# A change to a kernel

A Trainium2 kernel in raw Bass. Each change is traced through the code before it is run; then its result is given, and at the end why.

## The inputs

From the reference program:

~~~python
D_MODEL = 1024
BATCH = 1
SEQ = 256
DEPTH = 2
N_MEM = 256
EPS = 1e-6
Q_BLOCK = 128
FFN_DIM = 2816
A_HEADS = 4
A_Q_LORA = 384
A_KV_LORA = 256
A_NOPE = 128
A_ROPE = 64
A_V = 128
ROPE_BASE = 10000.0
B_HEADS = 4
B_HEAD_DIM = 128
B_WIDTH = B_HEADS * B_HEAD_DIM
B_CONV = 4
B_CHUNK = 128
C_HEADS = 8
C_Q_LORA = 384
C_KV_LORA = 256
C_NOPE = 128
C_V = 128
IDX_HEADS = 8
IDX_DIM = 64
TOPK_MAX = 256
X_HEADS = 4
X_HEAD_DIM = 128
AB_IN = A_Q_LORA + A_KV_LORA + A_ROPE + 3 * B_WIDTH
AB_SPLITS = (A_Q_LORA, A_Q_LORA + A_KV_LORA, A_Q_LORA + A_KV_LORA + A_ROPE,
             A_Q_LORA + A_KV_LORA + A_ROPE + B_WIDTH, A_Q_LORA + A_KV_LORA + A_ROPE + 2 * B_WIDTH)
AB_MIX = A_HEADS * A_V + B_WIDTH
C_IN = C_Q_LORA + C_KV_LORA + IDX_HEADS * IDX_DIM + IDX_DIM + IDX_HEADS
C_SPLITS = (C_Q_LORA, C_Q_LORA + C_KV_LORA, C_Q_LORA + C_KV_LORA + IDX_HEADS * IDX_DIM,
            C_Q_LORA + C_KV_LORA + IDX_HEADS * IDX_DIM + IDX_DIM)
N_EVEN = (DEPTH + 1) // 2
~~~

The reference program's inputs, by name, type and shape:

~~~text
x: float32 [1, 256, 1024]
mem: float32 [1, 256, 1024]
positions: int32 [1, 256]
norm_g: float32 [2, 8, 1024]
mem_norm_g: float32 [2, 1024]
ffn_w_gate: float32 [2, 2, 1024, 2816]
ffn_w_up: float32 [2, 2, 1024, 2816]
ffn_w_down: float32 [2, 2, 2816, 1024]
xa_wq: float32 [2, 1024, 512]
xa_wk: float32 [2, 1024, 512]
xa_wv: float32 [2, 1024, 512]
xa_wo: float32 [2, 512, 1024]
ab_w_in: float32 [1, 1024, 2240]
ab_w_out: float32 [1, 1024, 1024]
mla_cq_g: float32 [1, 384]
mla_ckv_g: float32 [1, 256]
mla_w_uq: float32 [1, 384, 768]
mla_w_ukv: float32 [1, 256, 1024]
ml_conv_w: float32 [1, 4, 512]
ml_conv_b: float32 [1, 512]
ml_wq: float32 [1, 4, 128, 128]
ml_wk: float32 [1, 4, 128, 128]
ml_w_gates: float32 [1, 1536, 8]
ml_b_gates: float32 [1, 8]
ml_gn_g: float32 [1, 512]
ml_skip: float32 [1, 512]
c_w_in: float32 [1, 1024, 1224]
c_w_out: float32 [1, 1024, 1024]
c_cq_g: float32 [1, 384]
c_ckv_g: float32 [1, 256]
c_w_uq: float32 [1, 384, 1024]
c_w_uk: float32 [1, 8, 256, 128]
c_w_uv: float32 [1, 8, 256, 128]
~~~

## The kernel

This version passes the check below. Parts that the changes do not touch are left out, as marked.

~~~python
import numpy as np
import concourse.bass as bass
from concourse import mybir
from contextlib import ExitStack
F32, F32R, I32 = mybir.dt.float32, mybir.dt.float32r, mybir.dt.int32
ALU, ACT, AX = mybir.AluOpType, mybir.ActivationFunctionType, mybir.AxisListType
P = 128
TOK, D, L = 256, 1024, 2
NT, KT = TOK // P, D // P
FF = 2816
PAIRS = FF // (2 * P)
EPS = 1e-6
# ... lines 13 to 30 left out
def weight_chunks(A):
# ... lines 32 to 36 left out
    def fill(s):
        if s in FILL:
            n, l, i = FILL[s][1], int(FILL[s][2]), int(FILL[s][4])
            add(FILL[s], A[f'xa_w{n}'][l, i])
# ... lines 41 to 68 left out
    add("og.0", cols(w, *AB_COLS[7][1:]))
    add("ua", cols(A['mla_w_uq'][0], 4 * HD, 4 * (HD + ROPE)),
        *(A[n][0].rearrange("h p n -> p h n") for n in ('ml_wq', 'ml_wk')), split=False)
    add("og.1", cols(w, *AB_COLS[8][1:]))
    rows("abo", A['ab_w_out'][0])
# ... lines 74 to 88 left out
AB_COLS = [("ab.0", 0, 256), ("ab.1", 256, 512), ("ab.2", 512, 704), ("xm.0", 704, 960), ("xm.1", 960, 1216),
           ("vm.0", 1216, 1472), ("vm.1", 1472, 1728), ("og.0", 1728, 1984), ("og.1", 1984, 2240)]
# ... lines 91 to 95 left out
UNITS += [("xa1", t, i) for t in range(NT) for i in range(2)]
FILL = {3: (0, 0), 4: (0, 1), 5: (1, 0), 6: (1, 1), 7: (2, 0)}
DSA_SPLITS = {1: "co.1", 3: "co.2", 5: "co.3"}
FILL = {1: "xk0.0", 2: "xk0.1", 3: "xk1.0", 4: "xk1.1", 6: "xv1.0"}
XA_FILL = [["xv0.0", "xv0.1"], ["xv1.1"]]
def key_tiles(u):
    kind, t, _ = UNITS[u]
    return NT if kind[:2] == "xa" else t + 1
def units_of(key):
    return [u for u, unit in enumerate(UNITS) if unit[0] == key]
def bank_uses():
    out = []
    def fill(s):
        if s in FILL:
            out.append(FILL[s])
    def ffn(s):
        fill(s)
        out.extend(f"{w}{s}.{p}{j}" for p in range(PAIRS) for w in "GU" for j in "ab")
    def names(text):
        out.extend(text.split())
    def cross(l, s):
        u = units_of(f"xa{l}")
        fill(s)
        xv = XA_FILL[l]
        out.extend([f"xq{l}.0", f"xq{l}.1", f"score{u[0]}", f"score{u[1]}"] +
                   [f"score{u[2]}", xv[0], f"pT{u[0]}"] +
                   xv[1:] + [f"pT{u[1]}", f"score{u[3]}", f"pv{u[0]}", f"pv{u[1]}",
                    f"pT{u[2]}", f"pT{u[3]}", f"pv{u[2]}", f"pv{u[3]}"])
    ffn(0)
    out.insert(out.index(f"G0.{PAIRS - 1}a"), "mrow")
# ... lines 126 to 132 stand in the diff
    ffn(4)
    fill(5)
    names("c.0 c.1 c.2 qi.0 kiT qi.1")
    out.extend(SPARSE.format(*units_of("dsa")).split())
    cross(1, 6)
    ffn(7)
    return out
RELEVANCE = [(0, 0), (0, 1), (1, 0), (1, 1), (0, 2), (0, 3), (1, 2), (1, 3)]
SPARSE = """
    rel0.0 rel0.1 rel1.0 rel1.1 ccqT.0 ccqT.1 cckvT rel0.2 rel0.3 cuq.0.0 rel1.2 rel1.3 cuk.0 cuq.0.1
    score{0} cuk.1 cuv.0.0 score{1} cuq.1.0 pT{0} cuk.2 cuv.1.0 pv{0} score{2} pT{1} cuq.1.1 cuk.3 pv{1} cuv.0.1
    score{3} pT{2} cuv.1.1 pv{2} score{4} pT{3} pv{3} score{5} pT{4} score{6} pv{4} pT{5} score{7} pv{5} pT{6}
    pv{6} pT{7} pv{7}"""
NORMS = ["pre0", "m", "post0", "pre1", "cq", "ckv", "post1", "pre2", "post2", "pre3", "post3", "pre4", "post4",
         "pre5", "ccq", "cckv", "post5", "pre6", "post6", "pre7", "post7"]
NORM_WIDTH = {"cq": QL, "ccq": QL, "ckv": KVL, "cckv": KVL}
FFNS = {0: 0, 3: 1, 4: 2, 7: 3}
RAW_INPUT = (0, 2, 3, 4, 5, 6, 7)
CROSSES = (2, 6)
LAST_USE = {"ua": "mk.1", "uqn": "uqn.1", "ukv": "v.1", "ca": "cuq.1.1", "cb": "cuv.1.1"}
UNSPLIT = ("ua", "ca", "cb")
IN_STAGE = {"xm.0": 1, "xv0.1": 2, "xv1.1": 6}
PAIRED = {"vm.0": "vm.1", "xv0.0": "xv0.1"}
RESIDENT = {"uqr": ("ua", 0), "mwq": ("ua", 1), "mwk": ("ua", 2), "cuq.0": ("ca", 0), "cuq.1": ("ca", 1), "cuk_0": ("ca", 2), "cuk_1": ("cb", 0), "cuv_0": ("cb", 1),
            "cuv_1": ("cb", 2)}
def build(nc, A, out):
    ctx = ExitStack()
    with ctx:
        def sb(name, shape, dt=F32):
            return ctx.enter_context(nc.sbuf_tensor(name, shape, dt))
# ... lines 163 to 176 left out
        KTs = sb("KTs", [P, 8, TOK])
# ... lines 178 to 258 left out
        scT = vmT.rearrange("p h n -> p (h n)").rearrange("p (t h n) -> p t h n", t=NT, h=4)
        sq = flat(V[:, 1, :, :]).rearrange("p (g n) -> p g n", g=8)
        state = flat(mkT)[:, 0:520].rearrange("p (h n) -> p h n", h=4)
# ... lines 262 to 268 left out
        C = {c[0]: n for n, c in enumerate(chunks)}
# ... lines 270 to 287 left out
        split_hi = sem("split_hi")
        memory_hi_half = sem("memory_hi_half")
# ... lines 290 to 353 left out
        def full(name):
            n = T[name]
            return bank_full[n % BANKS], n // BANKS + 1
# ... lines 357 to 403 left out
        def used(c):
# ... lines 405 to 407 left out
            return full(name + "b" if name[0] in "GU" else PAIRED.get(name, LAST_USE.get(name, name)))
# ... lines 409 to 426 left out
        def query_scale(u):
            kind, t, _ = UNITS[u]
            n = norm_no[f"pre{CROSSES[int(kind[2])]}"]
            return rstd[:, n, t:t + 1]
        LAST = {s: C[f"D{s}.{PAIRS - 1}"] for s in FFNS}
        LAST.update({1: C["abo.3"], 2: C["xo0.1"], 5: C["co.3"], 6: C["xo1.1"]})
# ... lines 433 to 438 left out
        def _(sp):
# ... lines 440 to 451 left out
            def load(c, src=None, i=0):
                if slot_before[c]:
                    sp.wait_ge(split_lo, slot_before[c] + 3 * TURN * i)
                if chunks[c][0] in ("D3.0", "D7.0"):
                    sp.wait_ge(*full(f"score{units_of('xa0' if chunks[c][0] == 'D3.0' else 'xa1')[3]}"))
# ... lines 457 to 505 left out
            while c < len(chunks):
# ... lines 507 to 509 left out
                else:
# ... lines 511 to 513 left out
                    elif name != "cb":
# ... lines 515 to 526 left out
        def _(pool):
# ... lines 528 to 539 left out
            def rms(name, t):
# ... lines 541 to 543 left out
                f = 4.0 if post and sub in FFNS else float(HD) if name[:3] == "pre" and sub in CROSSES else 1.0
# ... lines 545 to 579 left out
            for s in range(SUBS):
# ... lines 581 to 584 left out
                elif s in FFNS:
                    pool.wait_ge(g_lo_done, FFNS[s] * PAIRS + 2)
                else:
                    pool.wait_ge(prob_done, units_of(f"xa{CROSSES.index(s)}")[0] + 1)
# ... lines 589 to 610 left out
        def _(pe):
# ... lines 612 to 643 left out
            def token_terms_by_part(c, o, t, gate=None):
                k_, n = size(c)
                pe.wait_ge(split_hi, n_split[c])
# ... lines 647 to 664 left out
            def first_features(name, s):
                c = C[name]
                pe.wait_ge(split_hi, n_split[c])
# ... lines 668 to 690 left out
            def first_gate(name, s):
                c = C[name]
                pe.wait_ge(split_hi, n_split[c])
# ... lines 694 to 750 left out
            def first_up(name):
# ... lines 752 to 754 left out
                pe.wait_ge(split_hi, n_split[c])
# ... lines 756 to 766 left out
            def gate_or_up(name, i=0):
# ... lines 768 to 770 left out
                pe.wait_ge(split_hi, n_split[c] + 3 * TURN * i)
# ... lines 772 to 783 left out
            def gate_and_up(gate, up, i=0):
                outs = []
                for name in (gate, up):
                    c = C[name]
                    hi = w_hi[:, c % RING, :].rearrange("p (k n) -> p k n", k=KT)
                    pe.wait_ge(split_hi, n_split[c] + 3 * TURN * i)
# ... lines 790 to 838 left out
            def fill(s, half, out_=None):
                if s not in FILL:
                    return
                name = FILL[s]
# ... lines 843 to 901 left out
            def down_by_part(c, a_hi, a_lo):
                k_, n = size(c)
                hi, lo = (w[:, c % RING, 0:k_ * n].rearrange("p (k n) -> p k n", k=k_) for w in (w_hi, w_lo))
                pe.wait_ge(split_hi, n_split[c])
# ... lines 906 to 926 left out
            def down_0_by_part(c, a_hi, a_lo, final):
                k_, n = size(c)
                hi, lo = (w[:, c % RING, 0:k_ * n].rearrange("p (k n) -> p k n", k=k_) for w in (w_hi, w_lo))
                pe.wait_ge(split_hi, n_split[c])
# ... lines 931 to 942 left out
            def last_downs_1(pair, s, first=False, ready=None):
                for half in range(2):
                    for n, (c, a_hi, a_lo) in enumerate(pair):
# ... lines 946 to 953 left out
                        elif final:
# ... lines 955 to 974 left out
            def ffn(s):
# ... lines 976 to 1001 left out
                if s == 0:
                    g0, u0 = C["G0.0"], C["U0.0"]
                    n = len(STEPS)
                    by_steps("G0.0", STEPS, [(first_h_lo, q + 1) for q in range(n)],
                             [(first_w_hi, q + 1) for q in range(n - 1)] + [(split_hi, n_split[g0])],
                             [(first_w_lo, q + 1) for q in range(n - 1)] + [(split_lo, n_split[g0])])
                    by_steps("U0.0", [(0, 4), (4, 8)], [None, None], [(up_hi, 1), (split_hi, n_split[u0])],
                             [(up_lo, 1), (split_lo, n_split[u0])])
                elif s == 7:
# ... lines 1011 to 1088 left out
            def cross(l, s):
                u0, u1, u2, u3 = units_of(f"xa{l}")
# ... lines 1091 to 1112 left out
                scores(u3)
# ... lines 1114 to 1120 left out
                def third_values():
                    prob_transposes(u3)
                    values(u2)
                last_downs_0(pair, True, ready=lambda: ready(f"pv{u1}"), between=third_values)
                values(u3)
                ready(f"pv{u2}")
                last_downs_1(pair, s, True, ready=lambda: ready(f"pv{u3}"))
# ... lines 1128 to 1204 left out
            out_ = take("gT")
            for k, f in enumerate(feats):
                q = 32 * (k % 4)
                last = nc.tensor.matmul(out_[q:q + 32, 0:TOK], w_gates[:, k, :], f, start=(k < 4), stop=(k >= 8))
            filled("gT", last)
            for name in ("uqn.0", "uqn.1", "kT.0", "kT.1", "rT.0", "rT.1"):
                ready(name)
            scores(0)
            scores(1)
            ready("gT")
            out_ = take("gates")
            for t in range(NT):
                last = nc.tensor.matmul(out_[:, 8 * t:8 * t + 8], gT[:, P * t:P * (t + 1)], gate_pick[:, 0:8],
                                        start=True, stop=True)
            filled("gates", last)
            feature_major("og.0", h_hi, h_lo)
            prob_transposes(0)
            prob_transposes(1)
            pe.wait_ge(lf_done, 1)
            lf = small[:, 2:4, 0:4]
            up("cum", [(slice(0, 4), [(upper[:, :], lf[:, 0, :])]), (slice(4, 8), [(upper[:, :], lf[:, 1, :])]),
                       (slice(8, 12), [(ones[:, :], lf[:, 0, :])])])
            scores(2)
            scores(3)
            pe.wait_ge(gate_rows, 1)
            for t in range(NT):
                transposes(f"arow.{t}", [small[:, 10 + t, h:h + 1].to_broadcast([P, P]) for h in range(4)])
            feature_major("og.1", h_hi, h_lo)
            ready("v.0")
# ... lines 1234 to 1248 stand in the diff
                ready(f"S.{t}")
                transposes(f"scT.{t}", [sc[:, t, h, :] for h in range(4)])
            ready("state.0")
            ready("state.1")
            for i in range(2):
                up(f"qc.{i}", [(slice(256 * j, 256 * j + HD + 2),
                                [(mqT[:, 2 * i + j, P:2 * P], state[:, 2 * i + j, :])]) for j in range(2)])
            def numerators(t):
                ready(f"scT.{t}")
                for i in range(2):
                    up(f"num{t}.{i}", [(slice(256 * j, 256 * j + HD + 2),
                                              [(scT[:, t, 2 * i + j, :], vaug[:, t, 2 * i + j, :])])
                                             for j in range(2)])
            numerators(0)
            numerators(1)
            ready("pv3")
            down_rows("abo", 0, True)
            rows = (h_hi[:, 2:4], h_lo[:, 2:4], False, False)
            down_tile(C["abo.1"], 0, *rows)
            for i in range(2):
                pe.wait_ge(hn_done, i + 1)
                transposes(f"hnT.{i}", [hh[:, 4 * t + 2 * i + j, :] for j in range(2) for t in range(NT)])
            down_tile(C["abo.1"], 1, *rows).then_inc(down_done, 1)
            pe.wait_ge(out_f, 1)
            (c0, *a0), (c1, *a1) = last_rows("abo", 4)
            down_tile(c0, 0, *a0, False, False)
            pe.wait_ge(out_f, 2)
            down_0_by_part(c1, *a1, True).then_inc(y0_full, 1)
            last_downs_1(last_rows("abo", 4), 1)
# ... lines 1278 to 1328 left out
            def output_rows(i, t):
# ... lines 1330 to 1337 left out
                elif i == 3:
# ... lines 1339 to 1391 left out
            ffn(7)
            assert next(order, None) is None
        @block.scalar
        def _(act):
            done = [0]
            nxt = [0]
            def link(ins):
                done[0] += 1
                ins.then_inc(act_chain, 1)
                act.wait_ge(act_chain, done[0])
            def hi_half(c, i=0):
                k, n = size(c)
                act.wait_ge(*landed(c, i))
                name = chunks[c][0]
                if not isinstance(i, int) and name[0] == "G":
                    act.wait_ge(down_done, n_down[c + 2] - 2 + TURN * i)
                elif c >= RING:
                    s, v = used(c - RING)
                    act.wait_ge(s, v + (0 if s is down_done else 4 * TURN // BANKS) * i)
                if name[:2] in ("xk", "xv"):
                    for j in range(KT):
                        o = slice(n * j, n * (j + 1))
                        ins = nc.scalar.activation(w_hi[:, c % RING, o], raw_at(c)[:, o], ACT.Copy,
                                                   scale=mem_gain(name, j))
                    ins.then_inc(split_hi, 1)
                    return
                nc.scalar.activation(w_hi[:, c % RING, 0:k * n], raw_at(c)[:, 0:k * n], ACT.Copy)\
                    .then_inc(split_hi, 1)
            def split_to(c):
                while nxt[0] <= min(c, len(chunks) - 1):
# ... lines 1422 to 1437 stand in the diff
                    .then_inc(freed[name][0], 1)
            def square(name, t, src, half=0, unread=junk):
                before = squares[name] - (2 if half == 0 and name[:4] == "post" else 1)
                if before:
                    act.wait_ge(square_done[t], before)
                n = norm_no[name]
                nc.scalar.activation(unread[:, t, 0:src.shape[-1]], src, ACT.Square, accum_out=ss[:, n, t, half:half + 1])\
                    .then_inc(square_done[t], 1)
            def input_hi(s, t, halves=(0, 1)):
                for k in [4 * half + j for half in halves for j in range(4)]:
                    if quarters(s, t) and k % 2 == 0:
                        act.wait_ge(turned[t], 2 * (s - 1) + pieces_before(s) + k // 2 + 1)
                    elif k % 4 == 0:
                        act.wait_ge(turned[t], 2 * (s - 1) + (pieces_before(s) if t else 0) + k // 4 + 1)
                    ins = nc.scalar.activation(h_hi[:, k, P * t:P * (t + 1)], turned_at(s, t, k), ACT.Copy,
                                               scale=gain(s, k))
                    if k % 4 == 3 or quarters(s, t) and k % 2:
                        ins.then_inc(h_hi_done, 1)
            def square_half(s, last, t, half):
                act.wait_ge(*output_rows(s, t, half))
                square(f"post{s}", t, y[:, t, 512 * half:512 * (half + 1)], half)
            def boundary(s, last):
                fill = s + 1 in FILL
                split_to(last + 1)
                if s not in CROSSES and s != 5:
                    square_half(s, last, 0, 0)
                    square_half(s, last, 0, 1)
                if s + 1 == SUBS:
                    square_half(s, last, 1, 0)
                    square_half(s, last, 1, 1)
                elif s + 1 not in RAW_INPUT:
# ... lines 1469 to 1471 left out
                    square_half(s, last, 1, 0)
                    square_half(s, last, 1, 1)
# ... lines 1474 to 1477 left out
                    if fill:
                        evacuate_memory(FILL[s + 1])
                    input_hi(s + 1, 1)
                else:
                    if fill or s == 6:
                        split_to(last + 2)
                    square_half(s, last, 1, 0)
                    if s == 3:
                        square_half(s, last, 1, 1)
                    input_hi(s + 1, 0, [0])
                    if s + 1 in MIXERS:
                        input_hi(s + 1, 0, [1])
                        square_half(s, last, 1, 1)
                        split_to(last + 2)
                    elif s == 6:
                        input_hi(s + 1, 0, [1])
                        square_half(s, last, 1, 1)
                    else:
                        if s != 3:
                            square_half(s, last, 1, 1)
# ... lines 1498 to 1505 left out
                    if fill:
                        evacuate_memory(FILL[s + 1])
# ... lines 1508 to 1586 left out
            def output_hi(u):
                kind, t, pair = UNITS[u]
                act.wait_ge(*full(f"pv{u}"))
                nc.scalar.activation(h_hi[:, 2 * pair:2 * pair + 2, P * t:P * (t + 1)],
                                     bank(f"pv{u}")[:, 0:2 * P].rearrange("p (h n) -> p h n", h=2), ACT.Copy)\
                    .then_inc(o_hi_done, 1)
            def evacuate_memory(name):
# ... lines 1594 to 1596 left out
                elif name[2] == "0":
                    assert C["xv0.0"] % RING < C["xv0.1"] % RING
                    evacuate(name, XV[:, i, :])
                else:
                    evacuate(name, XV[:, :, 256 * i:256 * (i + 1)], bank(name).rearrange("p (t n) -> p t n", t=NT))
            def cross(l, s):
                u0, u1, u2, u3 = units_of(f"xa{l}")
                xv = XA_FILL[l]
                split_to(C[xv[0]])
                evacuate(f"xq{l}.0", QT[:, 0:2, :].rearrange("p h n -> p (h n)"))
                split_to(C[xv[0]] + 1)
                evacuate(f"xq{l}.1", QT[:, 2:4, :].rearrange("p h n -> p (h n)"))
                exps(u0)
                exps(u1)
                split_to(C[xv[0]] + 2)
                if l:
                    prob_copy(u0)
                    exps(u2)
                    evacuate_memory(xv[0])
                    prob_copy(u1)
                else:
                    evacuate_memory(xv[0])
                    prob_copy(u0)
                    exps(u2)
                split_to(C[f"xo{l}.1"])
                for name in xv[1:]:
                    evacuate_memory(name)
                if not l:
                    prob_copy(u1)
                output_hi(u0)
                output_hi(u1)
                prob_copy(u2)
# ... lines 1629 to 1645 stand in the diff
                for k in range(k0, k1):
                    nc.scalar.activation(h_hi[:, k, :], first_x(n, k), ACT.Copy, scale=first_gain[:, k:k + 1])\
                        .then_inc(first_h_hi, 1)
                nc.scalar.activation(w_hi[:, 0, TOK * k0:TOK * k1], first_w(n), ACT.Copy)\
                    .then_inc(split_hi if k1 == KT else first_w_hi, 1)
            for half in range(2):
                act.wait_ge(*(landed(1) if half else (first_up_load, 16)))
                o = slice(CH // 2 * half, CH // 2 * (half + 1))
                nc.scalar.activation(w_hi[:, 1, o], raw_at(1)[:, o], ACT.Copy).then_inc(split_hi if half else up_hi, 1)
            nxt[0] = 2
            split_to(2)
            for t in range(NT):
                act.wait_ge(x_load[t], 16)
                square("pre0", t, x[:, t, :])
            split_to(3)
            ffn(0)
            for i, (name, c0, c1) in enumerate(AB_COLS[:3]):
                split_to(C[name] + 2)
                lo, hi = 256 * i, min(c1, QL + KVL)
                src = bank(name).rearrange("p (t n) -> p t n", t=NT)
                act.wait_ge(*full(name))
                if c1 > hi:
                    nc.scalar.activation(rin[:, :, 4, :], src[:, :, hi - c0:c1 - c0], ACT.Copy)
                nc.scalar.activation(lat[:, :, lo:hi], src[:, :, lo - c0:hi - c0], ACT.Copy)\
                    .then_inc(freed[name][0], 1)
                if i == 0:
                    act.wait_ge(sin_args, 1)
                    nc.scalar.activation(ang[:, 2:4].rearrange("p a t n -> p (a t n)"),
                                         ang[:, 0:2].rearrange("p a t n -> p (a t n)"), ACT.Sin).then_inc(sin_done, 1)
            act.wait_ge(*freed["ab.1"])
# ... lines 1676 to 1684 left out
            def mlstm_values(i):
                act.wait_ge(*full(f"vm.{i}"))
# ... lines 1687 to 1693 left out
            for name, k in (("cqT.0", 0), ("cqT.1", 2), ("ckvT", 3)):
                n = 1 if name == "cqT.1" else 2
                act.wait_ge(*full(name))
# ... lines 1697 to 1708 left out
            split_to(C["og.0"])
# ... lines 1710 to 1712 left out
            split_to(C["og.1"])
            for t in range(NT):
                evacuate(f"v.{t}", V[:, 0, t, :])
            for i in range(2):
                act.wait_ge(*full(f"uqr.{i}"))
# ... lines 1718 to 1726 left out
            evacuate("rT.0", qrT[:, :, :].rearrange("p h n -> p (h n)"))
            evacuate("rT.1", krT[:, :, :].rearrange("p h n -> p (h n)"))
            evacuate("ktok", ktok.rearrange("p h n -> p (h n)"))
            evacuate("gT", gT, bank("gT")[:, 0:TOK])
            split_to(C["abo.0"])
            exps(0)
            exps(1)
            act.wait_ge(gate_abs, 1)
            link(nc.scalar.activation(small[:, 4:6, 0:4], small[:, 4:6, 0:4], ACT.Exp, scale=-1.0))
            nc.scalar.activation(small[:, 6:8, 0:4], small[:, 4:6, 0:4], ACT.Ln, bias=1.0).then_inc(gate_exp, 1)
            def output_gate(i):
                evacuate(f"og.{i}", ogT[:, 2 * i:2 * i + 2, :].rearrange("p h n -> p (h n)"))
            output_gate(0)
            prob_copy(0)
            prob_copy(1)
            exps(2)
            exps(3)
            split_to(C["abo.1"])
            act.wait_ge(key_decay_in, 1)
            nc.scalar.activation(small[:, 23, 0:4], small[:, 21, 0:4], ACT.Exp).then_inc(key_decay_done, 1)
            for t in range(NT):
                act.wait_ge(dm_done, t + 1)
                nc.scalar.activation(Dm[:, t].rearrange("p h n -> p (h n)"), Dm[:, t].rearrange("p h n -> p (h n)"),
                                     ACT.Exp).then_inc(decay_done, 1)
                if t == 0:
                    output_gate(1)
                    output_hi(0)
                    output_hi(1)
                    prob_copy(2)
                    prob_copy(3)
            act.wait_ge(ex_in, 1)
            nc.scalar.activation(small[:, 18:20, :].rearrange("p a n -> p (a n)")[:, 4:16],
                                 small[:, 16:18, :].rearrange("p a n -> p (a n)")[:, 4:16], ACT.Exp).then_inc(ex_done, 1)
# ... lines 1760 to 1770 stand in the diff
                    h = 2 * i + j
                    ins = nc.scalar.activation(qcs[:, h, :], bank(f"qc.{i}")[:, 256 * j:256 * j + HD + 2], ACT.Copy,
                                               scale=small[:, 18, 4 + h:5 + h])
                ins.then_inc(freed[f"qc.{i}"][0], 1)
            act.wait_ge(mean_done, 1)
            for g in range(8):
                ins = nc.scalar.activation(sq[:, g, :], nd[:, g // 4, g % 4, 0:HD], ACT.Square,
                                           bias=small[:, 21, g:g + 1], accum_out=small[:, 22, g:g + 1])
            ins.then_inc(dev_done, 1)
            act.wait_ge(*freed["og.1"])
            og = ogT[:, :, :].rearrange("p h n -> p (h n)")
            nc.scalar.activation(og, og, ACT.Sigmoid).then_inc(og_done, 1)
            split_to(C["abo.3"])
            for i in range(2):
                act.wait_ge(out_hi, i + 1)
                nc.scalar.activation(h_hi[:, 4 + 2 * i:6 + 2 * i, :], otmp[:, 2 * i:2 * i + 2, :], ACT.Copy)\
                    .then_inc(o_hi_done, 1)
            boundary(1, C["abo.3"])
            cross(0, 2)
            ffn(3)
            ffn(4)
            for i in range(2):
                split_to(C[f"c.{i}"] + 2)
                evacuate(f"c.{i}", lat[:, :, 256 * i:256 * (i + 1)],
                         bank(f"c.{i}").rearrange("p (t n) -> p t n", t=NT))
            split_to(C["c.2"] + 2)
            act.wait_ge(*freed["c.1"])
            act.wait_ge(*freed["c.2"])
            for name, a, b in (("ccq", 0, QL), ("cckv", QL, QL + KVL)):
# ... lines 1800 to 1816 left out
            for name, k in (("ccqT.0", 0), ("ccqT.1", 2), ("cckvT", 3)):
                n = 1 if name == "ccqT.1" else 2
                act.wait_ge(*full(name))
# ... lines 1820 to 1846 left out
            output_hi(us[0])
# ... lines 1848 to 1852 left out
            output_hi(us[1])
# ... lines 1854 to 1857 left out
            output_hi(us[2])
# ... lines 1859 to 1861 left out
            output_hi(us[3])
# ... lines 1863 to 1867 left out
            output_hi(us[4])
            output_hi(us[5])
            exps(us[7])
            prob_copy(us[6])
            square_half(5, C["co.3"], 0, 0)
            square_half(5, C["co.3"], 0, 1)
            output_hi(us[6])
            prob_copy(us[7])
            split_to(C["co.3"] + 1)
            output_hi(us[7])
# ... lines 1878 to 1880 left out
        def mlstm_and_mla(dve, link, split_to, lo_part, row_max, normalise, output_lo):
# ... lines 1882 to 1890 left out
            dve.wait_ge(*full("gates"))
# ... lines 1892 to 1904 left out
            split_to(C["abo.0"])
            dve.wait_ge(*full("cum"))
# ... lines 1907 to 1914 left out
            def state_scores(t):
                name = f"S.{t}"
                dve.wait_ge(decay_done, t + 1)
                dve.wait_ge(*full(name))
                nc.vector.scalar_tensor_tensor(sc[:, t], bank(name).rearrange("p (h n) -> p h n", h=4), HD ** -0.5,
                                               Dm[:, t], ALU.mult, ALU.mult).then_inc(freed[name][0], 1)
            tri = cmask[:, 0, 0:P].unsqueeze(1).to_broadcast([P, 4, P])
            for t in range(NT):
                name = f"arow.{t}"
                if t == 0:
                    dve.wait_ge(*full(name))
                    row = bank(name).rearrange("p (h n) -> p h n", h=4)
                    link(nc.vector.tensor_reduce(w0, row, AX.X, ALU.max))
                    nc.vector.tensor_tensor(Dm[:, t], row, tri, ALU.add).then_inc(freed[name][0], 1)
                else:
                    output_lo(0)
                    output_lo(1)
                    state_scores(0)
                dve.wait_ge(*freed[name])
                link(nc.vector.tensor_reduce(mj[:, t, :], Dm[:, t], AX.X, ALU.max))
                if t == 0:
                    link(nc.vector.tensor_scalar(w0, w0, 0.0, None, ALU.max))
                    nc.vector.tensor_tensor(sm[:, 21, 0:4], a_[:, 0, :], w0, ALU.subtract).then_inc(key_decay_in, 1)
                    link(nc.vector.tensor_tensor(mnew, btot, w0, ALU.add))
                    link(nc.vector.tensor_scalar(mj[:, 0, :], mj[:, 0, :], 0.0, None, ALU.max))
                else:
                    link(nc.vector.tensor_tensor(mj[:, 1, :], mj[:, 1, :], mnew, ALU.max))
                nc.vector.tensor_tensor(Dm[:, t], Dm[:, t], heads(mj[:, t, :]), ALU.subtract).then_inc(dm_done, 1)
                if t == 0:
                    dve.wait_ge(*full("arow.1"))
                    nc.vector.tensor_tensor(Dm[:, 1], bank("arow.1").rearrange("p (h n) -> p h n", h=4), tri, ALU.add)                        .then_inc(freed["arow.1"][0], 1)
                    normalise(2)
                    normalise(3)
                    dve.wait_ge(key_decay_done, 1)
                    dve.wait_ge(*freed["ktok"])
                    nc.vector.scalar_tensor_tensor(kw, ktok, HD ** -0.5, heads(sm[:, 23, 0:4]), ALU.mult, ALU.mult)\
                        .then_inc(kw_done, 1)
            ex = sm[:, 16:18, :]
            nc.vector.tensor_tensor(ex[:, 0, 4:8], mnew, mj[:, 1, :], ALU.subtract)
# ... lines 1954 to 1962 stand in the diff
                    dve.wait_ge(*full(name))
                    src = bank(name).rearrange("p (h n) -> p h n", h=2)[:, :, 0:HD + 2]
                    dst = nd[:, t, 2 * i:2 * i + 2, :]
                    if t == 0:
                        nc.vector.tensor_copy(dst, src).then_inc(freed[name][0], 1)
                    else:
                        dve.wait_ge(*freed[f"qc.{i}"])
                        nc.vector.tensor_tensor(dst, src, qcs[:, 2 * i:2 * i + 2, :], ALU.add)\
                            .then_inc(freed[name][0], 1)
                    dve.wait_ge(*freed[name])
            den = sm[:, 14, :]
            en = sm[:, 19, :]
            ndg = nd.rearrange("p t h n -> p (t h) n")
            dsum, nsum = (ndg[:, :, c:c + 1].rearrange("p g n -> p (g n)") for c in (HD, HD + 1))
            def groups(a):
                return a.unsqueeze(2).to_broadcast([P, 8, HD])
            mean = sm[:, 21, :]
            nc.vector.tensor_scalar(mean, nsum, -1.0 / HD, None, ALU.mult).then_inc(mean_done, 1)
            link(nc.vector.scalar_tensor_tensor(den, dsum, -1.0, dsum, ALU.mult, ALU.max))
            link(nc.vector.tensor_tensor(den, den, en, ALU.max))
            link(nc.vector.reciprocal(den, den))
            link(nc.vector.tensor_tensor(sm[:, 23, :], den, den, ALU.mult))
            dve.wait_ge(mean_done, 1)
            link(nc.vector.tensor_tensor(hh, ndg[:, :, 0:HD], groups(mean), ALU.add))
            lo_part(C["abo.2"], 0)
            dve.wait_ge(dev_done, 1)
            link(nc.vector.scalar_tensor_tensor(sm[:, 22, :], sm[:, 22, :], 1.0 / HD, sm[:, 23, :], ALU.mult, ALU.mult))
            nc.vector.tensor_scalar(sm[:, 20, :], sm[:, 22, :], EPS, None, ALU.add).then_inc(var_done, 1)
            lo_part(C["abo.2"], 1)
# ... lines 1992 to 2003 left out
            def normed(i, heads_of=(0, 1)):
                name = f"hnT.{i}"
                dve.wait_ge(*full(name))
# ... lines 2007 to 2025 left out
            split_to(C["abo.3"])
        output_counts = [0]
        @block.vector
        def _(dve):
# ... lines 2030 to 2035 left out
            def lo_half(c, i=0, j0=0, j1=None):
                k, n = size(c)
                dve.wait_ge(*((memory_hi_half, 1) if j1 else (split_hi, n_split[c] + 3 * TURN * i)))
                name = chunks[c][0]
                if name[:2] in ("xk", "xv"):
                    for j in range(j0, KT if j1 is None else j1):
# ... lines 2042 to 2045 left out
                    if j1 is None:
# ... lines 2047 to 2050 left out
            def split_to(c):
                while nxt[0] <= min(c, len(chunks) - 1):
                    if chunks[nxt[0]][2]:
                        lo_half(nxt[0])
                    nxt[0] += 1
            def lo_part(c, half):
                o = slice(CH // 2 * half, CH // 2 * (half + 1))
                dve.wait_ge(split_hi, n_split[c])
# ... lines 2059 to 2067 left out
            def input_lo(s, t, halves=(0, 1)):
                for k in [4 * half + j for half in halves for j in range(4)]:
                    if quarters(s, t) and k % 2 == 0:
                        dve.wait_ge(h_hi_done, 4 * (s - 1) + pieces_before(s) + 2 + k // 2 + 1)
                    elif k % 4 == 0:
                        dve.wait_ge(h_hi_done, 4 * (s - 1) + pieces_before(s) + 2 * t + k // 4 + 1)
                    o = (slice(None), k, slice(P * t, P * (t + 1)))
                    ins = nc.vector.scalar_tensor_tensor(h_lo[o], turned_at(s, t, k), gain(s, k),
                                                         h_hi[o].bitcast(F32), ALU.mult, ALU.subtract)
                    if k % 2:
                        ins.then_inc(input_done[t], 1)
            def input_rows(s, t):
                scale_rows(f"pre{s}", t, x[:, t, :], xn[:, t, :]).then_inc(xn_done[t], 1)
            def gained(s, t, halves=(0, 1)):
                for half in halves:
                    o = slice(512 * half, 512 * (half + 1))
                    dve.wait_ge(square_done[t], squares[f"post{s}"] - 1 + half)
                    dve.wait_ge(gain_full, 16 * (s + 1))
                    nc.vector.tensor_tensor(stage[:, t, o], y[:, t, o], gain_row[:, o], ALU.mult)\
                        .then_inc(stage_done, 1)
            def residual(s, t):
                n = norm_no[f"post{s}"]
                dve.wait_ge(stage_done, 2 * (NT * s + t + 1))
                dve.wait_ge(rstd_done[t], n + 1)
                for half in range(2):
                    o = slice(512 * half, 512 * (half + 1))
                    nc.vector.scalar_tensor_tensor(x[:, t, o], stage[:, t, o], rstd[:, n, t:t + 1], x[:, t, o],
                                                   ALU.mult, ALU.add).then_inc(x_done[t] if half else x_half[t], 1)
                dve.wait_ge(x_done[t], s + 1)
            def boundary(s, last):
                fill = s + 1 in FILL
# ... lines 2099 to 2105 stand in the diff
                    residual(s, 1)
                elif s + 1 not in RAW_INPUT:
                    lo_part(last + 1 + fill, 0)
                    input_rows(s + 1, 0)
                    gained(s, 1)
                    residual(s, 1)
                    input_lo(s + 1, 0)
                    lo_part(last + 1 + fill, 1)
                    input_rows(s + 1, 1)
                    split_to(last + 2 + fill)
                    input_lo(s + 1, 1)
                elif s != 4:
                    if s == 1:
                        split_to(last + 2)
                    gained(s, 1, [0])
                    if s in (2, 5):
                        split_to(last + 2)
                    if s == 6:
                        input_lo(s + 1, 0)
                    gained(s, 1, [1])
                    residual(s, 1)
                    for half in range(2):
                        for t in (1,) if s == 6 else range(NT):
                            input_lo(s + 1, t, [half])
                        if s == 3 and half == 0:
                            split_to(last + 2)
                    split_to(last + 2 + fill)
                else:
                    gained(s, 1, [0])
                    input_lo(s + 1, 0, [0])
                    if s + 1 in MIXERS:
                        input_lo(s + 1, 0, [1])
                    gained(s, 1, [1])
                    residual(s, 1)
# ... lines 2140 to 2145 left out
            def ffn(s):
                c0, base = C[f"G{s}.0"], FFNS[s] * PAIRS
                def sums(w, p, dst, i=0):
                    for j in range(2):
                        name = f"{w}{s}.{p}{'ab'[j]}"
                        dve.wait_ge(*later(full(name), 4 * TURN // BANKS, i))
# ... lines 2152 to 2172 left out
                def last_by_halves(p):
                    for j, (gu_sem, hi_sem, lo_sem) in enumerate(((gu_half, g_hi_half, g_lo_half),
                                                                  (gu_done, g_hi_done, g_lo_done))):
                        name, o = f"U{s}.{p}{'ab'[j]}", slice(TOK * j, TOK * (j + 1))
                        dve.wait_ge(*full(name))
# ... lines 2178 to 2247 left out
            def row_max(u):
                kind, t, pair = UNITS[u]
                name = f"score{u}"
                dve.wait_ge(*full(name))
                b = bank(name).rearrange("p (h n) -> p h n", h=2)
                if kind[:2] == "xa":
                    link(nc.vector.tensor_reduce(einv[:, u, :], b, AX.X, ALU.max))
                    dve.wait_ge(rstd_done[t], norm_no[f"pre{CROSSES[int(kind[2])]}"] + 1)
# ... lines 2256 to 2274 left out
                w = P * key_tiles(u)
                nc.vector.tensor_tensor(p_sb[:, u % 2, :, 0:w], p_sb[:, u % 2, :, 0:w],
                                        einv[:, u, :].unsqueeze(2).to_broadcast([P, 2, w]), ALU.mult)\
                    .then_inc(prob_done, 1)
            def output_lo(u):
                kind, t, pair = UNITS[u]
                output_counts[0] += 1
                dve.wait_ge(o_hi_done, output_counts[0])
                o = (slice(None), slice(2 * pair, 2 * pair + 2), slice(P * t, P * (t + 1)))
                nc.vector.tensor_tensor(h_lo[o], bank(f"pv{u}")[:, 0:2 * P].rearrange("p (h n) -> p h n", h=2),
                                        h_hi[o].bitcast(F32), ALU.subtract).then_inc(freed[f"pv{u}"][0], 1)
            def cross(l, s):
                u0, u1, u2, u3 = units_of(f"xa{l}")
                split_to(C[XA_FILL[l][0]])
                split_to(C[XA_FILL[l][0]] + 1)
                row_max(u0)
                row_max(u1)
                normalise(u0)
                normalise(u1)
                if l:
                    row_max(u2)
                split_to(C[XA_FILL[l][0]] + 2)
                if not l:
                    row_max(u2)
                normalise(u2)
                split_to(C[f"xo{l}.1"])
                output_lo(u0)
                output_lo(u1)
                row_max(u3)
                normalise(u3)
# ... lines 2305 to 2318 stand in the diff
                    dve.wait_ge(first_h_hi, k + 1)
                    ins = nc.vector.scalar_tensor_tensor(h_lo[:, k, :], first_x(n, k), first_gain[:, k:k + 1],
                                                         h_hi[:, k, :].bitcast(F32), ALU.mult, ALU.subtract)
                ins.then_inc(first_h_lo, 1)
                dve.wait_ge(*((split_hi, n_split[0]) if k1 == KT else (first_w_hi, n + 1)))
                o = slice(TOK * k0, TOK * k1)
                nc.vector.tensor_tensor(w_lo[:, 0, o], first_w(n), w_hi[:, 0, o].bitcast(F32), ALU.subtract)\
                    .then_inc(split_lo if k1 == KT else first_w_lo, 1)
            def up_low(half):
                dve.wait_ge(*((split_hi, n_split[1]) if half else (up_hi, 1)))
                o = slice(CH // 2 * half, CH // 2 * (half + 1))
                nc.vector.tensor_tensor(w_lo[:, 1, o], raw_at(1)[:, o], w_hi[:, 1, o].bitcast(F32), ALU.subtract)\
                    .then_inc(split_lo if half else up_lo, 1)
            up_low(0)
            for j in range(2):
                name = f"G0.0{'ab'[j]}"
                dve.wait_ge(*full(name))
                nc.vector.tensor_reduce(gs[:, 0, TOK * j:TOK * (j + 1)], bank(name).rearrange("p (a n) -> p n a", a=2),
                                        AX.X, ALU.add).then_inc(sum_done, 1)
            up_low(1)
            nxt[0] = 2
            ffn(0)
            split_to(C["ab.0"] + 2)
            dve.wait_ge(pos_load, 16)
            dve.wait_ge(const_done, 2)
            link(nc.vector.tensor_reduce(gate_pick[:, :], ident[:, :].rearrange("p (j n) -> p n j", j=4), AX.X, ALU.add))
            link(nc.vector.tensor_copy(pos[:, :], pos_i[:, :]))
            for t in range(NT):
                ins = nc.vector.tensor_scalar(ang[:, 0, t, :], inv_freq[:, :], pos[:, t:t + 1], None, ALU.mult)
            link(ins)
# ... lines 2349 to 2397 left out
            split_to(C["og.0"])
            split_to(C["og.1"])
# ... lines 2400 to 2412 left out
            boundary(1, C["abo.3"])
# ... lines 2414 to 2418 left out
            dve.wait_ge(*full("c.2"))
# ... lines 2420 to 2493 left out
            gained(5, 0)
            residual(5, 0)
# ... lines 2496 to 2502 left out
def laid_out(name, a):
    if name in ('ffn_w_gate', 'ffn_w_up'):
        a = a.reshape(L, 2, KT, P, PAIRS, 2 * P).transpose(0, 1, 4, 3, 2, 5)
    elif name == 'ffn_w_down':
        a = a.reshape(L, 2, PAIRS, 2, P, D).transpose(0, 1, 2, 4, 3, 5)
    elif name in ('xa_wq', 'xa_wk', 'xa_wv'):
        a = a.reshape(L, KT, P, 2, 2 * P).transpose(0, 3, 2, 1, 4)
    elif name == 'mla_w_uq':
# ... lines 2511 to 2541 left out
~~~

## The check

Each version is built for the chip and then run in the instruction-level simulator with its race detector on. The run must end, and the outputs must be finite and agree with the reference within bounds. A version can fail by a data race, a semaphore race, a deadlock, NaN or inf, wrong values, a read of memory that it has not written, or a refusal by the build. The simulator fills memory that was never written with NaN and refuses most reads of bytes that still belong to an earlier tile.

## Change 1, to the kernel above

~~~diff
--- before.py
+++ after.py
@@ -126,7 +126,7 @@
     fill(1)
     names("ab.0 ab.1 ab.2 xm.0 xm.1 vm.0 cqT.0 cqT.1 ckvT vm.1 uqn.0 uqn.1 kT.0 kT.1 v.0 v.1 uqr.0 uqr.1 "
           "mq.0 mq.1 mk.0 mk.1 vmT.0 vmT.1 rT.0 rT.1 ktok gT score0 score1 gates og.0 pT0 pT1 cum "
-          "score2 score3 arow.0 arow.1 og.1 pv0 pv1 S.0 S.1 pT2 pT3 state.0 state.1 pv2 pv3 scT.0 scT.1 qc.0 qc.1 "
+          "score2 score3 arow.0 arow.1 og.1 pv0 pv1 S.0 pT2 pT3 state.0 state.1 S.1 pv2 pv3 scT.0 scT.1 qc.0 qc.1 "
           "num0.0 num0.1 num1.0 num1.1 hnT.0 hnT.1")
     cross(0, 2)
     ffn(3)
@@ -1234,15 +1234,17 @@
             ready("v.1")
             values(0)
             values(1)
-            for t in range(NT):
+            def state_scores(t):
                 up(f"S.{t}", [(slice(P * h, P * (h + 1)), [(tile(mqT[:, h, :], t), tile(mkT[:, h, :], t))])
                               for h in range(4)])
+            state_scores(0)
             prob_transposes(2)
             prob_transposes(3)
             pe.wait_ge(kw_done, 1)
             for i in range(2):
                 up(f"state.{i}", [(slice(256 * j, 256 * j + HD + 2),
                                    [(kw[:, 2 * i + j, :], vaug[:, 0, 2 * i + j, :])]) for j in range(2)])
+            state_scores(1)
             values(2)
             values(3)
             for t in range(NT):
@@ -1422,16 +1424,19 @@
                     if chunks[nxt[0]][2]:
                         hi_half(nxt[0])
                     nxt[0] += 1
-            def memory_hi(c, half):
+            def memory_hi(c, j0, j1):
                 k, n = size(c)
-                if half == 0:
+                if j0 == 0:
                     act.wait_ge(*landed(c))
                     act.wait_ge(*used(c - RING))
-                for j in range(4 * half, 4 * half + 4):
+                for j in range(j0, j1):
                     o = slice(n * j, n * (j + 1))
                     ins = nc.scalar.activation(w_hi[:, c % RING, o], raw_at(c)[:, o], ACT.Copy,
                                                scale=mem_gain(chunks[c][0], j))
-                ins.then_inc(split_hi if half else memory_hi_half, 1)
+                    if j == 3:
+                        ins.then_inc(memory_hi_half, 1)
+                    elif j == KT - 1:
+                        ins.then_inc(split_hi, 1)
             def evacuate(name, dst, src=None, func=ACT.Copy, scale=1.0):
                 act.wait_ge(*full(name))
                 nc.scalar.activation(dst, bank(name) if src is None else src, func, scale=scale)\
@@ -1629,17 +1634,19 @@
                 exps(u3)
                 last = C[f"xo{l}.1"]
                 if s + 1 in FILL:
-                    memory_hi(last + 1, 0)
+                    memory_hi(last + 1, 0, 4)
+                else:
+                    split_to(last + 1)
                 prob_copy(u3)
                 output_hi(u2)
                 if s + 1 in FILL:
-                    memory_hi(last + 1, 1)
+                    memory_hi(last + 1, 4, 6)
+                square_half(s, last, 0, 0)
+                output_hi(u3)
+                square_half(s, last, 0, 1)
+                if s + 1 in FILL:
+                    memory_hi(last + 1, 6, 8)
                     nxt[0] = last + 2
-                else:
-                    split_to(last + 1)
-                output_hi(u3)
-                square_half(s, last, 0, 0)
-                square_half(s, last, 0, 1)
                 boundary(s, last)
             for n, (k0, k1) in enumerate(STEPS):
                 act.wait_ge(first_load[n], 16)
@@ -1760,11 +1767,11 @@
             for i in range(2):
                 evacuate(f"state.{i}", state[:, 2 * i:2 * i + 2, :],
                          bank(f"state.{i}").rearrange("p (h n) -> p h n", h=2)[:, :, 0:HD + 2])
-            split_to(C["abo.2"])
             output_hi(2)
             output_hi(3)
             for t in range(NT):
                 evacuate(f"scT.{t}", scT[:, t].rearrange("p h n -> p (h n)"))
+            split_to(C["abo.2"])
             for i in range(2):
                 act.wait_ge(*full(f"qc.{i}"))
                 for j in range(2):
@@ -1954,9 +1961,9 @@
             link(nc.vector.tensor_tensor(ex[:, 1, :].rearrange("p (t n) -> p t n", t=NT), bc, mj, ALU.add))
             nc.vector.tensor_scalar(ex[:, 1, :], ex[:, 1, :], -1.0, None, ALU.mult).then_inc(ex_in, 1)
             state_scores(1)
-            split_to(C["abo.1"])
             output_lo(2)
             output_lo(3)
+            split_to(C["abo.1"])
             for t in range(NT):
                 for i in range(2):
                     name = f"num{t}.{i}"
@@ -2099,7 +2106,7 @@
                 split_to(last + 1)
                 if s not in CROSSES and s != 5:
                     gained(s, 0)
-                if s != 5:
+                if s not in CROSSES and s != 5:
                     residual(s, 0)
                 if s + 1 == SUBS:
                     gained(s, 1)
@@ -2305,14 +2312,15 @@
                 c = C[f"xo{l}.1"] + 1
                 if s + 1 in FILL:
                     lo_half(c, j1=4)
+                else:
+                    split_to(c)
                 output_lo(u2)
                 output_lo(u3)
+                gained(s, 0)
+                residual(s, 0)
                 if s + 1 in FILL:
                     lo_half(c, j0=4)
                     nxt[0] = c + 1
-                else:
-                    split_to(c)
-                gained(s, 0)
                 boundary(s, C[f"xo{l}.1"])
             for n, (k0, k1) in enumerate(STEPS):
                 for k in range(k0, k1):
~~~

### Trace

1. Hunks in diff order.
- `bank_uses`: `S.1` moves from behind `S.0` to behind `state.1`. This renumbers `S.1`, `pT2`, `pT3`, `state.0` and `state.1` over the PSUM banks.
- PE mixer: the `for t` loop becomes `state_scores(0)`, the transposes of 2 and 3, the `state` products, then `state_scores(1)`. It reads `mqT` and `mkT`.
- ACT `memory_hi(c, j0, j1)`: `split_hi` and `memory_hi_half` increments are now chosen by `j`.
- ACT `cross`: the pieces become 0-4, 4-6 and 6-8, with both token-0 squares between them.
- ACT mixer: `split_to(C["abo.2"])` moves behind the `scT` evacuations.
- DVE mixer: `split_to(C["abo.1"])` moves behind `output_lo(3)`.
- DVE `boundary` and `cross`: `residual(s, 0)` moves for s in `CROSSES`, and `lo_half(c, j0=4)` goes behind it.

2. Bank order against PE order. The list reads `pv0 pv1 S.0 pT2 pT3 state.0 state.1 S.1 pv2 pv3`. PE issues `values(0)`, `values(1)`, `state_scores(0)`, `prob_transposes(2)`, `prob_transposes(3)`, the two `state` products, `state_scores(1)`, `values(2)`, `values(3)`. The two agree name by name, and the total is unchanged, so names from `pv2` on keep their banks.

3. Can a renumbered bank wait for ever? The value of `BANKS` is on left-out lines; 8 is taken, as the PSUM size suggests. With `pv0` = a, the earlier uses are `cum` a-6, `score2` a-5, `score3` a-4, `arow.0` a-3, `arow.1` a-2, `og.1` a-1. The new pairs are `S.0` a+2 after `cum`, `pT2` a+3 after `score2`, `pT3` a+4 after `score3`, `state.0` a+5 after `arow.0`, `state.1` a+6 after `arow.1`, and `S.1` a+7 after `og.1`. DVE frees both `arow` banks in its t = 0 trip, and ACT frees `og.1` in `output_gate(1)` after `decay_done` 1. None of these needs `S.1`. Later, `scT.1` follows `pT2`, `qc.0` follows `pT3`, `qc.1` follows `state.0`, `num0.0` follows `state.1` and `num0.1` follows `S.1`. All of those are released before their successors are needed. No cycle appears.

4. DVE `state_scores(1)` waits `decay_done` 2 and `full("S.1")`. PE needs `kw_done` before `S.1`; DVE gives it at t = 0. `ex_in` is incremented before `state_scores(1)`, so ACT can go on. No deadlock here either.

5. Operands of the moved matmul. It reads `tile(mkT[:, h, :], t)`. Does anything overwrite `mkT` between the old and the new place? The setup has `state = flat(mkT)[:, 0:520].rearrange("p (h n) -> p h n", h=4)`. So `state` lies over the first 520 columns of `mkT`, with 130 columns per head.

6. With four heads of 256 tokens, head h of `mkT` covers columns 256h to 256h+255, and tile 1 covers 256h+128 to 256h+255. `S.1` therefore reads 128-255, 384-511, 640-767 and 896-1023. The evacuation `evacuate(f"state.{i}", state[:, 2 * i:2 * i + 2, :], ...)` writes 0-259 for i = 0 and 260-519 for i = 1. The overlaps are 128-255 with the first evacuation and 384-511 with the second.

7. What held this in the old order? PE issued `S.0` and `S.1` before `state.0`. The Trainium skill (PSUM page) says matmuls start and complete in program order, so `full("state.0")` on ACT implied that both reads of `mkT` were over. In the new order `S.1` follows `state.1`, so neither `full("state.0")` nor `full("state.1")` says anything about `S.1`.

8. Is there another wait on ACT that closes it? Its printed waits from `act.wait_ge(key_decay_in, 1)` up to the evacuations are `key_decay_in` 1, `dm_done` 1, `full` of `og.1`, those in `output_hi(0)`, `output_hi(1)`, `prob_copy(2)` and `prob_copy(3)`, `dm_done` 2, and `ex_in` 1.
- `dm_done` 2 comes from DVE after `state_scores(0)`, which needs only `S.0`.
- `ex_in` comes from the line `.then_inc(ex_in, 1)`, which stands directly before `state_scores(1)` on DVE, so it precedes the wait on `full("S.1")`.
- `pT2` and `pT3` precede `state.0` on PE.
None reaches `S.1`.

9. The opposite direction: does PE hold the read until the evacuation has ended? Before `S.1` it waits `kw_done` and the release of the bank's previous use, `og.1`. The lines `ready("state.0")` and `ready("state.1")` come only after `scT.1`. So PE read and ACT write are unordered both ways. The engines are independent processors with semaphores as their only order, as the Trainium skill's architecture page states. If ACT wins, `S.1` multiplies by state values. Either way the two accesses are concurrent to a race detector.

10. `S.0` as a check: it still stands before `state.0` on PE, so its reads of columns 0-127, 256-383 and 512-639 stay covered by the in-order completion. `mqT` is read and not overwritten by `state`. Only `S.1` is exposed.

11. `memory_hi`. Call (0, 4) ends at j = 3 and increments `memory_hi_half`. Call (4, 6) runs j = 4, 5 with no increment. Call (6, 8) increments `split_hi` at j = 7. Each counter gets one increment as before, and `lo_half(c, j0=4)` waits on `split_hi`. This is sound.

12. `cross`. ACT takes both squares of token tile 0 before pieces 6-8; DVE does `gained` and `residual` before the second low half. PE produces tile 0 in `last_downs_0`, ahead of `values(u3)`, and that needs no chunk `last + 1`. For s = 2, 3 is in `FILL`; for s = 6, 7 is not, and `split_to` runs on both engines. `boundary` skips the second `residual` for s in `CROSSES`, so it is applied once.

13. The two moved `split_to` calls. `output_hi(2)`, `output_hi(3)`, the `scT` evacuations and `output_lo(2)`, `output_lo(3)` depend on `values` and `scT`, which PE issues before any `abo` product. Delaying the splits closes no loop on the printed lines.

14. Weighing: the `cross` and split moves hold. The moved `S.1` reads `mkT` columns that ACT overwrites as `state`, with no order on any schedule. Stale or mixed scores would be a consequence of that same race, so the forecast is a data race on SBUF.

Verdict before the run: it fails with a data race (chance of passing: 4 in 100).

### Result

The version failed with a data race.

~~~text
RaceCondition: Single-core race (core 0)
WRITE(KTs) without proper synchronization with prior op READ(KTs) which is PE instruction #1624, but this WRITE is only synchronized with PE instructions through #1621.
Prior Instruction I-2520 :  PE Matmult wait:S[bank_read1]>=12 out=[dt.float32@psum_set+2560:[[4096, 128], [1, 128]]] in=[dt.float32@KTs_set+1152:[[2048, 128], [1, 128]], dt.float32@QT_set+1152:[[2048, 128], [1, 128]]] start_tensor_calc=True stop_tensor_calc=True tile_size=(128, 128) tile_position=(0, 0) 
Current Instruction I-6975 : ACT Activation wait:S[bank_full3]>=23 out=[dt.float32@KTs_set+1024:[[2048, 128], [1, 260]]] in=[dt.float32@psum_set+3584:[[4096, 128], [256, 2], [1, 130]], 0, 1, 0] func=ActivationFunctionType.Copy  update:S[bank_read3]++1
~~~

## Trying a fix

Steps 5 to 9 found this. PE #1624 is the head-0 product of `S.1`, reading `KTs_set+1152`. The ACT write at `KTs_set+1024`, 260 columns, is the evacuation of `state.0`, ordered only through PE #1621. `S.1` must precede `state.0` on PE and in `bank_uses`.

~~~diff
--- before.py
+++ after.py
@@ -127,5 +127,5 @@
     names("ab.0 ab.1 ab.2 xm.0 xm.1 vm.0 cqT.0 cqT.1 ckvT vm.1 uqn.0 uqn.1 kT.0 kT.1 v.0 v.1 uqr.0 uqr.1 "
           "mq.0 mq.1 mk.0 mk.1 vmT.0 vmT.1 rT.0 rT.1 ktok gT score0 score1 gates og.0 pT0 pT1 cum "
-          "score2 score3 arow.0 arow.1 og.1 pv0 pv1 S.0 pT2 pT3 state.0 state.1 S.1 pv2 pv3 scT.0 scT.1 qc.0 qc.1 "
+          "score2 score3 arow.0 arow.1 og.1 pv0 pv1 S.0 pT2 pT3 S.1 state.0 state.1 pv2 pv3 scT.0 scT.1 qc.0 qc.1 "
           "num0.0 num0.1 num1.0 num1.1 hnT.0 hnT.1")
     cross(0, 2)
@@ -1241,9 +1241,9 @@
             prob_transposes(2)
             prob_transposes(3)
+            state_scores(1)
             pe.wait_ge(kw_done, 1)
             for i in range(2):
                 up(f"state.{i}", [(slice(256 * j, 256 * j + HD + 2),
                                    [(kw[:, 2 * i + j, :], vaug[:, 0, 2 * i + j, :])]) for j in range(2)])
-            state_scores(1)
             values(2)
             values(3)
~~~

`full("state.0")` again implies that both score products have finished, while `S.1` stays behind both transposes. The message's banks and counts imply `BANKS` is 4, not 8. Then `S.1` follows `pv1`, `state.0` follows `S.0`, `state.1` follows `pT2`, and `pv3` follows `S.1`; each release comes without its successor. No cycle appears. The remaining risk is a hidden fault in the `cross` hunks, which run later, or in left-out aliases. Chance of passing: 86 in 100.

The patched version passed the check.

The run confirms that the patched version passes the whole check; it was not run on a chip. The patch cures the fault by restoring the order on PE. The try's "must precede" is too strict: a wait on ACT for `full("S.1")` before the `state.0` evacuation would close this race too. It gives up part of the change: `S.1` stays behind the transposes but no longer behind the `state` products. The `cross` hunks and the two moved `split_to` calls passed together with it, so neither is proven alone. The printed lines show no second place to mend.

## Why change 1 failed

A write over an aliased buffer that another engine reads needs a wait that covers the last read of the old contents. Before change 1, `S.1` stood ahead of `state.0` on PE, and matmuls complete in program order, so `full("state.0")` on ACT covered both reads of `mkT`. Change 1 issued `S.1` behind both `state` products, so neither `full("state.0")` nor `full("state.1")` covered its reads any more.

A chip is exposed too: engines are ordered only by semaphores, so `S.1` could multiply state values. The failing version was not run on one.

The trace in hindsight. Steps 5 to 9 decided it, and the message confirms the first overlap, 128 to 255.

Step 3 is false: "8 is taken". `state.0` has index 91 in the failing version's `bank_uses`, and 91 = 4 * 22 + 3, which gives bank 3 and value 23, so `BANKS` is 4. Its pairs fall with it: `S.1` follows `pT2`, `state.0` follows `pv1`, `state.1` follows `S.0`, and `scT.1` follows `S.1`.

Step 9 repeats it: "the bank's previous use, `og.1`"; it is `pT2`. The race is untouched, since that release lets PE start and does not hold ACT.

Step 6's columns rested on the left-out definition of `mkT`; the printed offsets agree. The patched version changes the bank order again, so it says nothing of the one that change 1 wrote.

To carry over. When a matmul is moved behind another on PE, list the buffers that alias its operands and check whether a later writer relied on the old issue order through the other matmul's completion wait.
